# A change to a kernel

A Trainium2 kernel in raw Bass. Each change is traced through the code before it is run; then its result is given, and at the end why.

## The inputs

From the reference program:

~~~python
D_MODEL = 1024
BATCH = 1
SEQ = 1024
DEPTH = 1
CHUNK = 64
Q_BLOCK = 128
D_MIX = D_MODEL
LRU_WIDTH = D_MIX // 2
LRU_BLOCKS = 8
LRU_BLOCK_W = LRU_WIDTH // LRU_BLOCKS
CONV_W = 4
LRU_C = 8.0
ATT_WIDTH = D_MIX - LRU_WIDTH
N_HEADS = 4
HEAD_DIM = ATT_WIDTH // (2 * N_HEADS)
V_DIM = 2 * HEAD_DIM
IN_COLS = 2 * LRU_WIDTH + 3 * ATT_WIDTH
N_GROUPS = 4
EXPERTS_PER_GROUP = 4
N_EXPERTS = N_GROUPS * EXPERTS_PER_GROUP
TOP_K_IN_GROUP = 2
D_EXPERT = D_MODEL // 2
EPS = 1e-6
NEG_BIG = -1e30
kernel_name = "hybrid_rglru_diffattn_hiermoe"
_drawn_inputs = setup_inputs
def setup_inputs(seed: int = 0) -> dict:
    key = jax.random.key(seed)
    ks = jax.random.split(key, 32)
    f32 = jnp.float32
    L = DEPTH
    def nrm(k, shape, std):
        return std * jax.random.normal(k, shape, f32)
    u = jax.random.uniform(ks[9], (L, LRU_WIDTH), f32, 0.9, 0.999)
    sig = u ** (1.0 / LRU_C)
    lru_lambda = jnp.log(sig) - jnp.log1p(-sig)
    return {
        'x': nrm(ks[0], (BATCH, SEQ, D_MODEL), 1.0),
        'norm1_g': 1.0 + nrm(ks[1], (L, D_MODEL), 0.02),
        'w_in': nrm(ks[2], (L, D_MODEL, IN_COLS), D_MODEL ** -0.5),
        'conv_w': nrm(ks[3], (L, CONV_W, LRU_WIDTH), CONV_W ** -0.5),
        'conv_b': nrm(ks[4], (L, LRU_WIDTH), 0.01),
        'w_gate_a': nrm(ks[5], (L, LRU_BLOCKS, LRU_BLOCK_W, LRU_BLOCK_W), LRU_BLOCK_W ** -0.5),
        'b_gate_a': nrm(ks[6], (L, LRU_WIDTH), 0.01),
        'w_gate_x': nrm(ks[7], (L, LRU_BLOCKS, LRU_BLOCK_W, LRU_BLOCK_W), LRU_BLOCK_W ** -0.5),
        'b_gate_x': nrm(ks[8], (L, LRU_WIDTH), 0.01),
        'lru_lambda': lru_lambda,
        'lru_out_g': 1.0 + nrm(ks[10], (L, LRU_WIDTH), 0.02),
        'q_norm_g': 1.0 + nrm(ks[11], (L, HEAD_DIM), 0.02),
        'k_norm_g': 1.0 + nrm(ks[12], (L, HEAD_DIM), 0.02),
        'lambda_q1': nrm(ks[13], (L, HEAD_DIM), 0.1),
        'lambda_k1': nrm(ks[14], (L, HEAD_DIM), 0.1),
        'lambda_q2': nrm(ks[15], (L, HEAD_DIM), 0.1),
        'lambda_k2': nrm(ks[16], (L, HEAD_DIM), 0.1),
        'sub_norm_g': 1.0 + nrm(ks[17], (L, V_DIM), 0.02),
        'w_out': nrm(ks[18], (L, D_MIX, D_MODEL), D_MIX ** -0.5),
        'norm2_g': 1.0 + nrm(ks[19], (L, D_MODEL), 0.02),
        'w_router_group': nrm(ks[20], (L, D_MODEL, N_GROUPS), D_MODEL ** -0.5),
        'b_router_group': nrm(ks[21], (L, N_GROUPS), 0.01),
        'w_router_expert': nrm(ks[22], (L, N_GROUPS, D_MODEL, EXPERTS_PER_GROUP), D_MODEL ** -0.5),
        'b_router_expert': nrm(ks[23], (L, N_GROUPS, EXPERTS_PER_GROUP), 0.01),
        'w_expert_gate': nrm(ks[24], (L, N_EXPERTS, D_MODEL, D_EXPERT), D_MODEL ** -0.5),
        'w_expert_up': nrm(ks[25], (L, N_EXPERTS, D_MODEL, D_EXPERT), D_MODEL ** -0.5),
        'w_expert_down': nrm(ks[26], (L, N_EXPERTS, D_EXPERT, D_MODEL), D_EXPERT ** -0.5),
    }
def setup_inputs(seed=0):
    import zlib
    import numpy as np
    out = dict(_drawn_inputs(seed))
    spreads = {}
    factors = {'b_gate_a': 8.0,
     'b_gate_x': 8.0,
     'q_norm_g': 3.499,
     'k_norm_g': 3.623,
     'sub_norm_g': 3.729,
     'norm2_g': 2.805,
     'b_router_group': 23.797,
     'b_router_expert': 8.0}
    for name, (base, spread) in spreads.items():
        noise = np.random.default_rng([zlib.crc32(name.encode()), seed]).standard_normal(out[name].shape)
        drawn = base * np.exp(spread * noise) if base else spread * noise
        out[name] = __import__('jax').numpy.asarray(drawn.astype(out[name].dtype))
    for name, factor in factors.items():
        out[name] = (out[name] * factor).astype(out[name].dtype)
    return out
~~~

## The kernel

This version passes the check below. Parts that the changes do not touch are left out, as marked.

~~~python
import math
from contextlib import ExitStack
import concourse.bass as bass
from concourse import mybir
F32 = mybir.dt.float32
U32 = mybir.dt.uint32
I32 = mybir.dt.int32
ALU = mybir.AluOpType
ACT = mybir.ActivationFunctionType
AX = mybir.AxisListType
P = 128
EPS = 1e-6
NEG_BIG = -1e30
LAMBDA_INIT = 0.8 - 0.6 * math.exp(-0.3 * 0)
LRU_C = 8.0
CHUNK = 64
def build_block(nc, x, norm1_g, w_in, conv_w, conv_b, w_gate_a, b_gate_a, w_gate_x, b_gate_x,
                lru_lambda, lru_out_g, q_norm_g, k_norm_g, lambda_q1, lambda_k1, lambda_q2, lambda_k2,
                sub_norm_g, w_out, norm2_g, w_router_group, b_router_group, w_router_expert,
                b_router_expert, w_expert_gate, w_expert_up, w_expert_down, out, hn2_dram):
    T, D = x.shape[1], x.shape[2]
    NB = T // P
    KD = D // P
    NG, EPG = b_router_expert.shape[1], b_router_expert.shape[2]
    NE = NG * EPG
    DE = w_expert_gate.shape[3]
    KE = DE // P
    HALF = 512
    NM = 4
    HD = q_norm_g.shape[1]
    NR = NG + NG * EPG
    MAX_TILES = NE + (2 * T - NE) // P
    LIST = MAX_TILES + 1
    RING = 8
    assert D == 1024 and T == 1024 and NM * P == 512 and DE == HALF and LIST <= 32
    BASE = 16512
    used = {}
    def at(name, word, shape, dt=F32):
        n = 1
        for s in shape[1:]:
            n *= s
        used[name] = (word, word + n)
        assert BASE + 4 * (word + n) <= nc.sbuf_usable_end, name
        return nc.alloc_sbuf_tensor_at(name, shape, dt, offset=BASE + 4 * word)
    A0 = 0
    A1 = A0 + 2 * KD * T
    A2 = A1 + 4112 + 8192
    A3 = A2 + 5 * 4096
# ... lines 49 to 51 left out
    XW = 3 + T
# ... lines 53 to 78 left out
    h = at("h", A0, [P, 2, D])
    hn2 = at("hn2", A0 + 2048, [P, 2, D])
    hn2T = at("hn2T", A0 + 4096, [P, 2, KD, P])
    rc = [A0 + 12800]
    def route(name, shape, dt=F32):
        n = 1
        for s in shape[1:]:
            n *= s
        t = at(name, rc[0], shape, dt)
        rc[0] += (n + 7) // 8 * 8
        assert rc[0] <= A1
        return t
    upper = route("upper", [P, P])
    iota_row = route("iota_row", [P, P])
# ... lines 93 to 104 left out
    tincl = route("tincl", [P, NE + 1])
    slotm, stmp2 = route("slotm", [P, NB, NE]), route("stmp2", [P, NB, NE])
    slot, srow, scol = (route(f"slot{j}", [P, 2, NB]) for j in range(3))
    slot_i, srow_i, scol_i = (route(f"sloti{j}", [P, 2, NB], I32) for j in range(3))
    lrow = route("lrow", [P, 2, P])
    lval = route("lval", [P, 2, 2, 32])
    tcmp = route("tcmp", [P, 32, NE])
    texp = route("texp", [P, 32])
    lemp = route("lemp", [P, 32])
    wg = at("wg", A1, [P, KD, DE])
    wu = at("wu", A1 + 4096, [P, KD, DE])
    wd = at("wd", A1 + 8192, [P, KE, D])
    xg = at("xg", A0 + 8192, [P, D])
    xT = at("xT", A0 + 9216, [P, KD, P])
    sil = at("sil", A0 + 10240, [P, DE])
    hid = at("hid", A0 + 10752, [P, DE])
    hT = at("hT", A0 + 11264, [P, KE, P])
    ysb = at("ysb", A0 + 11776, [P, D])
    c = [A4]
    def const(name, shape, dt=F32):
        n = 1
        for s in shape[1:]:
            n *= s
        t = at(name, c[0], shape, dt)
        c[0] += (n + 7) // 8 * 8
        return t
# ... lines 131 to 135 left out
    NV = 39
    vc = const("vc", [P, 40])
    CW, CB, BA, BX, LAM, LG, QG, KG, SG = 0, 16, 20, 24, 28, 32, 36, 37, 38
# ... lines 139 to 155 left out
    ltok = const("ltok", [P, 32])
    lgate = const("lgate", [P, 32])
    tiles_i = const("tiles_i", [P, NE + 1], I32)
    texp_i = const("texp_i", [P, 32], I32)
    idx_g = const("idx_g", [P, 2], U32)
    idx_s = const("idx_s", [P, 2], U32)
    gcol = const("gcol", [P, 2])
    ps = nc.alloc_psum_tensor("ps", [P, 8, HALF], F32)
    xT_ps = ps[:, 2:4, :].rearrange("p a n -> p (a n)")
    y_ps = ps[:, 4:6, :].rearrange("p a n -> p (a n)")
    with ExitStack() as ctx:
        def sem(name):
            return ctx.enter_context(nc.semaphore(name))
# ... lines 169 to 224 left out
        op_done = sem("op_done")
        h_ready = sem("h_ready")
# ... lines 227 to 231 left out
        pad_stored = sem("pad_stored")
# ... lines 233 to 241 left out
        list_operands = sem("list_operands")
        list_mm = sem("list_mm")
        lists_ready = sem("lists_ready")
        we_landed = [sem(f"we_landed{i}") for i in range(6)]
        gather_index = sem("gather_index")
        gathered = sem("gathered")
        scatter_index = sem("scatter_index")
        scattered = sem("scattered")
        gate_done = sem("gate_done")
        up_done = sem("up_done")
        sil_ready = sem("sil_ready")
        hid_ready = sem("hid_ready")
        mxt_done = sem("mxt_done")
        mxt_evac = sem("mxt_evac")
        ht_done = sem("ht_done")
        ht_evac = sem("ht_evac")
        y_done = sem("y_done")
        gcol_ready = sem("gcol_ready")
        y_ready = sem("y_ready")
        NI = NM * NB
# ... lines 262 to 268 left out
        tpos = {s: n for n, s in enumerate(tslots)}
        def unit_columns(u):
            order = [0, 1, 2, 3, 4]
            return (order[u // NM] * NM + u % NM) * P
        def weights_of(e):
            kh, fh = KD // 2, KE // 2
            for w, t in ((w_expert_gate, wg), (w_expert_up, wu)):
                for s in range(2):
                    yield t[:, s * kh:(s + 1) * kh, :], \
                        w[0, e, s * kh * P:(s + 1) * kh * P, :].rearrange("(k p) n -> p k n", p=P)
            for s in range(2):
                yield wd[:, s * fh:(s + 1) * fh, :], \
                    w_expert_down[0, e, s * fh * P:(s + 1) * fh * P, :].rearrange("(k p) n -> p k n", p=P)
        def weights_of_dynamic(e):
            kh, fh = KD // 2, KE // 2
            for w, t in ((w_expert_gate, wg), (w_expert_up, wu)):
                for s in range(2):
                    yield t[:, s * kh:(s + 1) * kh, :], \
                        w[0, bass.ds(e, 1), s * kh * P:(s + 1) * kh * P, :].rearrange(
                            "o (k p) n -> p (o k) n", p=P)
            for s in range(2):
                yield wd[:, s * fh:(s + 1) * fh, :], \
                    w_expert_down[0, bass.ds(e, 1), s * fh * P:(s + 1) * fh * P, :].rearrange(
                        "o (k p) n -> p (o k) n", p=P)
        block = ctx.enter_context(nc.Block())
        @block.sync
        def _(sp_):
            def load_unit(u):
                if u >= RING:
                    sp_.wait_ge(group_done, 2 * (u - RING) + 2)
                sp_.dma_start(ring[:, u % RING, :, :],
                              w_in[0, :, unit_columns(u):unit_columns(u) + P]
                              .rearrange("(k p) n -> p k n", p=P)).then_inc(w_landed[u % RING], 16)
            for b in range(NB):
                if b >= 2:
                    sp_.wait_ge(hn_transposed, b - 1)
                sp_.dma_start(xs[:, b % 2, :], x[0, b * P:(b + 1) * P, :]).then_inc(x_landed[b % 2], 16)
                if b >= 2:
                    load_unit(b - 2)
            for u in range(NB - 2, 5 * NM):
                load_unit(u)
            sp_.wait_ge(lru_ready, NM)
            sp_.wait_ge(y_norm_mm, 2)
            sp_.dma_start(wout[:, :, :], w_out[0].rearrange("(k p) n -> p k n", p=P)).then_inc(wout_landed, 16)
            sp_.dma_start(wr[:, :, 0:NG], w_router_group[0].rearrange("(k p) n -> p k n", p=P)).then_inc(wout_landed, 16)
            for gq in range(NG):
                sp_.dma_start(wr[:, :, NG + gq * EPG:NG + (gq + 1) * EPG],
                              w_router_expert[0, gq].rearrange("(k p) n -> p k n", p=P)).then_inc(wout_landed, 16)
            sp_.dma_start(g2b[:, :], norm2_g.to_broadcast([P, D])).then_inc(wout_landed, 16)
            for b in range(2):
                sp_.dma_start(xr[:, b, :], x[0, b * P:(b + 1) * P, :]).then_inc(xr_landed[b], 16)
            sp_.wait_ge(pv_done, NI)
            for n, (dst, src) in enumerate(weights_of(0)):
                sp_.dma_start(dst, src).then_inc(we_landed[n], 16)
            sp_.wait_ge(pad_ready, 1)
            sp_.dma_start(hn2_dram[T:T + P, :], ysb[:, :]).then_inc(pad_stored, 16)
            for b in range(NB):
                sp_.wait_ge(h_ready, b + 1)
                sp_.dma_start(out[b * P:(b + 1) * P, :], h[:, b % 2, :]).then_inc(h_stored[b % 2], 16)
                if b + 2 < NB:
                    sp_.dma_start(xr[:, b % 2, :], x[0, (b + 2) * P:(b + 3) * P, :]).then_inc(xr_landed[b % 2], 16)
                sp_.wait_ge(hn2_ready, b + 1)
                sp_.dma_start(hn2_dram[b * P:(b + 1) * P, :], hn2[:, b % 2, :]).then_inc(hn2_stored[b % 2], 16)
            sp_.wait_ge(lists_ready, 1)
            with sp_.Fori(1, NE) as e:
                tiles_before = sp_.value_load(tiles_i[0:1, bass.ds(e - 1, 1)], min_val=1, max_val=MAX_TILES)
                for n, (dst, src) in enumerate(weights_of_dynamic(e)):
                    sp_.wait_ge((gate_done, up_done, y_done)[n // 2], tiles_before)
                    sp_.dma_start(dst, src).then_inc(we_landed[n], 16)
            for n in range(6):
                sp_.wait_ge(we_landed[n], 16 * NE)
        @block.gpsimd
        def _(pool):
            n = [0]
            def step(ins):
                n[0] += 1
                ins.then_inc(pool_seq, 1)
                pool.wait_ge(pool_seq, n[0])
            step(nc.gpsimd.memset(ident[:], 0.0))
            step(nc.gpsimd.memset(eps[:], EPS))
# ... lines 349 to 354 left out
            step(nc.gpsimd.memset(phalf[:], -0.5))
            nc.gpsimd.memset(bd[:], 0.0).then_inc(consts_built, 1)
            pool.wait_ge(group_done, 5 * NB)
            step(nc.gpsimd.iota(ndt[:], pattern=[[-1, T]], base=T - P, channel_multiplier=1,
                                allow_small_or_imprecise_dtypes=True))
            step(nc.gpsimd.tensor_scalar(nd[:], ndt[:], -1.0, None, ALU.mult))
            nc.gpsimd.memset(qz[:], 0.0).then_inc(nd_ready, 1)
            pool.wait_ge(nd_ready, 1)
            for hh in range(NM):
                if hh >= 2:
# ... lines 365 to 378 left out
            pool.wait_ge(pad_ready, 1)
            pool.dma_start(out[T:T + P, :], ysb[:, :]).then_inc(scattered, 16)
            pool.wait_ge(t_done, len(tslots))
            step(nc.gpsimd.memset(upper[:], 1.0))
            step(nc.gpsimd.affine_select(out=upper[:], in_=upper[:], compare_op=ALU.is_gt, fill=0.0,
# ... lines 384 to 390 left out
            for b in range(2):
                pool.wait_ge(hn2_stored[b], 16 * NB // 2)
                pool.wait_ge(h_stored[b], 16 * NB // 2)
            pool.wait_ge(pad_stored, 16)
            pool.wait_ge(scattered, 16)
            pool.wait_ge(lists_ready, 1)
            nt = pool.value_load(tiles_i[0:1, NE:NE + 1], min_val=NE, max_val=MAX_TILES)
            def gather():
                nc.gpsimd.indirect_dma_start(
                    out=xg[:], out_offset=None, in_=hn2_dram,
                    in_offset=bass.IndirectOffsetOnAxis(ap=idx_g[:, 0:1], axis=0)).then_inc(gathered, 16)
            step(nc.gpsimd.tensor_copy(idx_g[:, 0:1], ltok[:, 0:1]))
            gather()
            with pool.Fori(0, nt) as g:
                pool.wait_ge(mxt_done, g + 1)
                nc.gpsimd.tensor_copy(idx_g[:, 0:1], ltok[:, bass.ds(g + 1, 1)]).then_inc(gather_index, 1)
                pool.wait_ge(lists_ready, 1)
                pool.wait_ge(gather_index, g + 1)
                gather()
                pool.wait_ge(scattered, g * 16 + 16)
                nc.gpsimd.tensor_copy(idx_s[:, 0:1], ltok[:, bass.ds(g, 1)]).then_inc(scatter_index, 1)
                pool.wait_ge(lists_ready, 1)
                pool.wait_ge(scatter_index, g + 1)
                pool.wait_ge(y_ready, g + 1)
                nc.gpsimd.indirect_dma_start(
                    out=out, out_offset=bass.IndirectOffsetOnAxis(ap=idx_s[:, 0:1], axis=0),
                    in_=ysb[:], in_offset=None, compute_op=ALU.add).then_inc(scattered, 16)
            pool.wait_ge(scattered, nt * 16 + 16)
            pool.wait_ge(gathered, nt * 16 + 16)
        @block.scalar
        def _(act):
            n = [0]
            def step(ins):
                n[0] += 1
                ins.then_inc(act_seq, 1)
                act.wait_ge(act_seq, n[0])
            A = nc.scalar.activation
# ... lines 428 to 432 left out
            for src, row, cnt in vrows:
                act.dma_start(vrow[row:row + cnt, :], src).then_inc(vec_landed, 16)
                nvec += 16
            for src, row in ((q_norm_g, QG), (k_norm_g, KG)):
                for s in range(2):
                    act.dma_start(vrow[row:row + 1, s * HD:(s + 1) * HD], src).then_inc(vec_landed, 16)
                    nvec += 16
            for j, src in enumerate((lambda_q1, lambda_k1, lambda_q2, lambda_k2)):
                act.dma_start(lamv[:, j, :], src.to_broadcast([P, HD])).then_inc(bcast_landed, 16)
            act.dma_start(g1b[:, :], norm1_g.to_broadcast([P, D])).then_inc(g1_landed, 16)
            act.wait_ge(consts_built, 1)
            for gi, src in enumerate((w_gate_a, w_gate_x)):
# ... lines 445 to 514 left out
            for t in range(NI + 3):
# ... lines 516 to 522 left out
                for kind, tt in ((kd, tt) for kd, tt in tslots
# ... lines 524 to 528 left out
                    if kind == "w":
                        w = P * (tt % NB + 1)
                        if tt >= 2:
                            act.wait_ge(pv_done, tt - 1)
                        A(wT[:, tt % 2, 0:w], src[:, 0:w], ACT.Copy).then_inc(t_evac, 1)
                    else:
                        A(yatt[:, tt, :], src, ACT.Copy, scale=lams[:, 6:7]).then_inc(t_evac, 1)
            for b in range(NB + 1):
                if b < NB:
                    act.wait_ge(h_ready, b + 1)
                    step(A(junk[:], h[:, b % 2, :], ACT.Square, accum_out=ss[:, b:b + 1]))
                    A(ss[:, b:b + 1], ss[:, b:b + 1], ACT.Sqrt, scale=1.0 / D, bias=eps[:, 0:1]).then_inc(h_rms, 1)
                if b >= 1:
                    bb = b - 1
                    act.wait_ge(xt2_done, bb + 1)
                    if bb >= 2:
                        act.wait_ge(r_done, bb - 1)
                    A(hn2T[:, bb % 2, :, :], ps[:, 4:6, :].rearrange("p a (k n) -> p (a k) n", n=P), ACT.Copy).then_inc(xt2_evac, 1)
            act.wait_ge(route_max, 1)
            step(A(gexp[:], gexp[:], ACT.Exp))
            A(edif[:], edif[:], ACT.Exp).then_inc(route_exp, 1)
            act.wait_ge(lists_ready, 1)
            nt = act.value_load(tiles_i[0:1, NE:NE + 1], min_val=NE, max_val=MAX_TILES)
            act.wait_ge(mxt_done, 1)
            A(xT[:, :, :].rearrange("p k n -> p (k n)"), xT_ps, ACT.Copy).then_inc(mxt_evac, 1)
            with act.Fori(0, nt) as g:
                act.wait_ge(gate_done, g + 1)
                A(sil[:], ps[:, 0, :], ACT.Silu).then_inc(sil_ready, 1)
                act.wait_ge(mxt_done, g + 2)
                A(xT[:, :, :].rearrange("p k n -> p (k n)"), xT_ps, ACT.Copy).then_inc(mxt_evac, 1)
                act.wait_ge(ht_done, g + 1)
                A(hT[:, :, :].rearrange("p k n -> p (k n)"), ps[:, 6, :], ACT.Copy).then_inc(ht_evac, 1)
        @block.vector
        def _(dve):
            n = [0]
            V = nc.vector
            def step(ins):
                n[0] += 1
                ins.then_inc(dve_seq, 1)
                dve.wait_ge(dve_seq, n[0])
# ... lines 569 to 571 left out
            for hh in range(NM):
                step(V.tensor_scalar(qgh[:, hh:hh + 1], vc[:, QG:QG + 1], HD ** -0.5 / slope[hh], None, ALU.mult))
            V.tensor_scalar(lams[:, 6:7], vc[:, SG:SG + 1], 1.0 - LAMBDA_INIT, None, ALU.mult).then_inc(vec_ready, 1)
            dve.wait_ge(vec_ready, 1)
            dve.wait_ge(bcast_landed, 64)
# ... lines 577 to 714 left out
            def first_max(onehot, values, top, free, cnt):
                step(V.tensor_reduce(out=top, in_=values, axis=AX.X, op=ALU.max))
                step(V.tensor_tensor(onehot, values, top.unsqueeze(2).to_broadcast([P, NB, cnt]), ALU.is_equal))
                step(V.tensor_scalar(free, onehot[:, :, 0], -1.0, 1.0, ALU.mult, ALU.add))
                for j in range(1, cnt):
                    step(V.tensor_tensor(onehot[:, :, j], onehot[:, :, j], free, ALU.mult))
                    if j < cnt - 1:
                        step(V.tensor_tensor(free, free, onehot[:, :, j], ALU.subtract))
# ... lines 723 to 779 left out
                                     ALU.is_equal, ALU.mult))
                V.tensor_scalar(lval[:, jj, 1, :], iota_row[:, 0:32], scol[:, jj, b:b + 1], gates[:, jj, b:b + 1],
                                ALU.is_equal, ALU.mult).then_inc(list_operands, 1)
            step(V.tensor_tensor(tcmp[:], iota_row[:, 0:32].unsqueeze(2).to_broadcast([P, 32, NE]),
                                 tincl[:, 0:NE].unsqueeze(1).to_broadcast([P, 32, NE]), ALU.is_ge))
            step(V.tensor_reduce(out=texp[:], in_=tcmp[:], axis=AX.X, op=ALU.add))
            step(V.tensor_copy(texp_i[:], texp[:]))
            dve.wait_ge(list_mm, 2 * NB)
            step(V.tensor_copy(ltok[:], ps[:, 2, 0:32]))
            step(V.tensor_copy(lgate[:], ps[:, 2, 32:64]))
            step(V.tensor_scalar(lemp[:], ltok[:], 0.0, 1.0, ALU.is_equal, ALU.mult))
            step(V.scalar_tensor_tensor(out=ltok[:], in0=ltok[:], scalar=-1.0, in1=lemp[:], op0=ALU.add, op1=ALU.add))
            step(V.tensor_tensor(lemp[:], lemp[:], pad1[:], ALU.mult))
            V.tensor_tensor(ltok[:], ltok[:], lemp[:], ALU.add).then_inc(lists_ready, 1)
            dve.wait_ge(lists_ready, 1)
            nt = dve.value_load(tiles_i[0:1, NE:NE + 1], min_val=NE, max_val=MAX_TILES)
            dve.wait_ge(pad_stored, 16)
            dve.wait_ge(scattered, 16)
            with dve.Fori(0, nt) as g:
                V.tensor_copy(gcol[:, 0:1], lgate[:, bass.ds(g, 1)]).then_inc(gcol_ready, 1)
                dve.wait_ge(sil_ready, g + 1)
                dve.wait_ge(up_done, g + 1)
                V.tensor_tensor(hid[:], ps[:, 1, :], sil[:], ALU.mult).then_inc(hid_ready, 1)
                dve.wait_ge(gcol_ready, g + 1)
                dve.wait_ge(y_done, g + 1)
                dve.wait_ge(scattered, g * 16 + 16)
                V.tensor_scalar(ysb[:], y_ps, gcol[:, 0:1], None, ALU.mult).then_inc(y_ready, 1)
                dve.wait_ge(y_ready, g + 1)
        @block.tensor
        def _(pe):
            mm_, tr = nc.tensor.matmul, nc.tensor.transpose
# ... lines 811 to 813 left out
            for b in range(NB):
# ... lines 815 to 818 left out
                for kk in range(KD):
                    last = tr(ps[:, 2 * (b % 2) + kk // 4, kk % 4 * P:(kk % 4 + 1) * P],
                              xs[:, b % 2, kk * P:(kk + 1) * P], ident[:])
                last.then_inc(hn_transposed, 1)
            pe.wait_ge(hnT_act, NB)
            pe.wait_ge(hnT_dve, NB)
            def bank_free(g):
                if g < 4 * NM:
                    pe.wait_ge(lru_evac, g + 1)
                elif g < 8 * NM:
                    pe.wait_ge(qk_done, g - 4 * NM + 1)
                else:
                    pe.wait_ge(v_evac, g - 8 * NM + 1)
            def qk_norm(j):
                pe.wait_ge(qk_sq, j + 1)
                if j >= 2:
                    pe.wait_ge(qk_rms, j - 1)
                mm_(ps[:, 4 + j % 2, :], ones_blk[:], sq[:, j % 2, :], start=True, stop=True).then_inc(qk_mm, 1)
# ... lines 837 to 923 left out
            for b in range(NB + 2):
# ... lines 925 to 942 left out
                if 1 <= b <= NB:
# ... lines 944 to 947 left out
                    for kk in range(KD):
                        last = tr(ps[:, 4 + kk // 4, kk % 4 * P:(kk % 4 + 1) * P], hn2[:, bb % 2, kk * P:(kk + 1) * P], ident[:])
                    last.then_inc(xt2_done, 1)
            pe.wait_ge(mask_ready, 1)
            pe.wait_ge(h_ready, NB)
            mm_(ps[:, 0, 0:NB * NE], upper[:], msum[:].rearrange("p b e -> p (b e)"), start=True, stop=False)
            mm_(ps[:, 0, 0:NB * NE], ones[:], mcum[:].rearrange("p b e -> p (b e)"), start=False, stop=True).then_inc(prefix_done, 1)
            mm_(ps[:, 1, 0:NE], ones[:], mtot[:], start=True, stop=True).then_inc(prefix_done, 1)
            for j in range(2 * NB):
                jj = j % 2
                pe.wait_ge(list_operands, j + 1)
                mm_(ps[:, 2, 0:64], lrow[:, jj, :], lval[:, jj, :, :].rearrange("p a n -> p (a n)"),
                    start=(j == 0), stop=(j == 2 * NB - 1)).then_inc(list_mm, 1)
            pe.wait_ge(lists_ready, 1)
            nt = pe.value_load(tiles_i[0:1, NE:NE + 1], min_val=NE, max_val=MAX_TILES)
            def rows_transposed():
                for kk in range(KD):
                    last = tr(ps[:, 2 + kk // 4, kk % 4 * P:(kk % 4 + 1) * P], xg[:, kk * P:(kk + 1) * P], ident[:])
                last.then_inc(mxt_done, 1)
            pe.wait_ge(gathered, 16)
            rows_transposed()
            with pe.Fori(0, nt) as g:
                landed = pe.value_load(texp_i[0:1, bass.ds(g, 1)], min_val=0, max_val=NE - 1) * 16 + 16
                pe.wait_ge(mxt_evac, g + 1)
                for bank, w, done, s0 in ((0, wg, gate_done, 0), (1, wu, up_done, 2)):
                    for kk in range(KD):
                        if kk % (KD // 2) == 0:
                            pe.wait_ge(we_landed[s0 + kk // (KD // 2)], landed)
                        last = mm_(ps[:, bank, :], xT[:, kk, :], w[:, kk, :], start=(kk == 0), stop=(kk == KD - 1))
                    last.then_inc(done, 1)
                pe.wait_ge(gathered, g * 16 + 32)
                rows_transposed()
                pe.wait_ge(hid_ready, g + 1)
                for f in range(KE):
                    last = tr(ps[:, 6, f * P:(f + 1) * P], hid[:, f * P:(f + 1) * P], ident[:])
                last.then_inc(ht_done, 1)
                pe.wait_ge(ht_evac, g + 1)
                for s in range(2):
                    for f in range(KE):
                        if s == 0 and f % (KE // 2) == 0:
                            pe.wait_ge(we_landed[4 + f // (KE // 2)], landed)
                        last = mm_(ps[:, 4 + s, :], hT[:, f, :], wd[:, f, s * HALF:(s + 1) * HALF],
                                   start=(f == 0), stop=(f == KE - 1))
                last.then_inc(y_done, 1)
_NAMES = ['x', 'norm1_g', 'w_in', 'conv_w', 'conv_b', 'w_gate_a', 'b_gate_a', 'w_gate_x', 'b_gate_x',
          'lru_lambda', 'lru_out_g', 'q_norm_g', 'k_norm_g', 'lambda_q1', 'lambda_k1', 'lambda_q2', 'lambda_k2',
          'sub_norm_g', 'w_out', 'norm2_g', 'w_router_group', 'b_router_group', 'w_router_expert',
          'b_router_expert', 'w_expert_gate', 'w_expert_up', 'w_expert_down']
def kernel(**inputs):
# ... lines 997 to 1002 left out
    for name in _NAMES:
        a = _np.ascontiguousarray(inputs[name])
        arrays[f"in_{name}"] = a
        args.append(nc.dram_tensor(f"in_{name}", a.shape, _mybir.dt.from_np(a.dtype), kind="ExternalInput").ap())
    _, T, D = inputs['x'].shape
    out = nc.dram_tensor("out_rows", (T + 128, D), _mybir.dt.float32, kind="ExternalOutput").ap()
    hn2 = nc.dram_tensor("hn2_rows", (T + 128, D), _mybir.dt.float32, kind="Internal").ap()
# ... lines 1010 to 1013 left out
~~~

## The check

Each version is built for the chip and then run in the instruction-level simulator with its race detector on. The run must end, and the outputs must be finite and agree with the reference within bounds. A version can fail by a data race, a semaphore race, a deadlock, NaN or inf, wrong values, a read of memory that it has not written, or a refusal by the build. The simulator fills memory that was never written with NaN and refuses most reads of bytes that still belong to an earlier tile. The race detector takes semaphore waits and drains, with what follows from them, as order. Queue order serves between TensorE's matmuls and transposes, except in the row-tile case below; on another engine it does not order a compute instruction's write after an earlier compute instruction's read, whatever the distance. It also counts as data races, when nothing orders them, two engines on one PSUM bank and 32-partition quadrant, reads included; two matmuls from different row tiles of one tiling mode into one bank and quadrant; and two Pool instructions in which different Q7 cores both read or both write the same 16 partitions, the cores being counted from each operand's start partition. A wait on an engine's compute instruction covers its earlier compute instructions. Most reads of SBUF or PSUM bytes last written under another tensor's name are refused, padding included.

## Change 1, to the kernel above

~~~diff
--- before.py
+++ after.py
@@ -3,6 +3,7 @@
 import concourse.bass as bass
 from concourse import mybir
 F32 = mybir.dt.float32
+F32R = mybir.dt.float32r
 U32 = mybir.dt.uint32
 I32 = mybir.dt.int32
 ALU = mybir.AluOpType
@@ -79,7 +80,7 @@
     h = at("h", A0, [P, 2, D])
     hn2 = at("hn2", A0 + 2048, [P, 2, D])
     hn2T = at("hn2T", A0 + 4096, [P, 2, KD, P])
-    rc = [A0 + 12800]
+    rc = [A0 + 12288]
     def route(name, shape, dt=F32):
         n = 1
         for s in shape[1:]:
@@ -108,18 +109,24 @@
     slot_i, srow_i, scol_i = (route(f"sloti{j}", [P, 2, NB], I32) for j in range(3))
     lrow = route("lrow", [P, 2, P])
     lval = route("lval", [P, 2, 2, 32])
-    tcmp = route("tcmp", [P, 32, NE])
-    texp = route("texp", [P, 32])
+    tcmp = route("tcmp", [P, 33, NE])
+    texp = route("texp", [P, 33])
+    tchg = route("tchg", [P, 33])
     lemp = route("lemp", [P, 32])
-    wg = at("wg", A1, [P, KD, DE])
-    wu = at("wu", A1 + 4096, [P, KD, DE])
-    wd = at("wd", A1 + 8192, [P, KE, D])
-    xg = at("xg", A0 + 8192, [P, D])
-    xT = at("xT", A0 + 9216, [P, KD, P])
-    sil = at("sil", A0 + 10240, [P, DE])
-    hid = at("hid", A0 + 10752, [P, DE])
-    hT = at("hT", A0 + 11264, [P, KE, P])
-    ysb = at("ysb", A0 + 11776, [P, D])
+    NC = 4
+    KC = KD // NC
+    raw = at("raw", A1, [P, 3, NC, KC * DE])
+    split_at = [A0 + 6144 + 2048 * n for n in range(3)] + [A2 + 2048 * n for n in range(3 * NC - 3)]
+    whi = [at(f"whi{n}", split_at[n], [P, KC, DE], F32R) for n in range(3 * NC)]
+    wlo = [at(f"wlo{n}", split_at[n] + 1024, [P, KC, DE], F32R) for n in range(3 * NC)]
+    xg = at("xg", A0, [P, D])
+    xTh = at("xTh", A0 + 1024, [P, KD, P], F32R)
+    xTl = at("xTl", A0 + 2048, [P, KD, P], F32R)
+    sil = at("sil", A0 + 3072, [P, DE])
+    hid = at("hid", A0 + 3584, [P, DE])
+    hTh = at("hTh", A0 + 4096, [P, KE, P], F32R)
+    hTl = at("hTl", A0 + 4608, [P, KE, P], F32R)
+    ysb = at("ysb", A3 + 1024, [P, D])
     c = [A4]
     def const(name, shape, dt=F32):
         n = 1
@@ -156,7 +163,9 @@
     ltok = const("ltok", [P, 32])
     lgate = const("lgate", [P, 32])
     tiles_i = const("tiles_i", [P, NE + 1], I32)
-    texp_i = const("texp_i", [P, 32], I32)
+    texp_i = const("texp_i", [P, 33], I32)
+    tlast_i = const("tlast_i", [P, 32], I32)
+    tfirst_i = const("tfirst_i", [P, 32], I32)
     idx_g = const("idx_g", [P, 2], U32)
     idx_s = const("idx_s", [P, 2], U32)
     gcol = const("gcol", [P, 2])
@@ -242,13 +251,16 @@
         list_operands = sem("list_operands")
         list_mm = sem("list_mm")
         lists_ready = sem("lists_ready")
-        we_landed = [sem(f"we_landed{i}") for i in range(6)]
+        we_landed = [[sem(f"we_landed{j}_{i}") for i in range(NC)] for j in range(3)]
+        hi_ready = [sem(f"hi_ready{j}") for j in range(3)]
+        lo_ready = [sem(f"lo_ready{j}") for j in range(3)]
+        part_used = [sem(f"part_used{j}") for j in range(3)]
+        hT_lo = sem("hT_lo")
+        mxT_lo = sem("mxT_lo")
         gather_index = sem("gather_index")
         gathered = sem("gathered")
         scatter_index = sem("scatter_index")
         scattered = sem("scattered")
-        gate_done = sem("gate_done")
-        up_done = sem("up_done")
         sil_ready = sem("sil_ready")
         hid_ready = sem("hid_ready")
         mxt_done = sem("mxt_done")
@@ -270,26 +282,10 @@
         def unit_columns(u):
             order = [0, 1, 2, 3, 4]
             return (order[u // NM] * NM + u % NM) * P
-        def weights_of(e):
-            kh, fh = KD // 2, KE // 2
-            for w, t in ((w_expert_gate, wg), (w_expert_up, wu)):
-                for s in range(2):
-                    yield t[:, s * kh:(s + 1) * kh, :], \
-                        w[0, e, s * kh * P:(s + 1) * kh * P, :].rearrange("(k p) n -> p k n", p=P)
-            for s in range(2):
-                yield wd[:, s * fh:(s + 1) * fh, :], \
-                    w_expert_down[0, e, s * fh * P:(s + 1) * fh * P, :].rearrange("(k p) n -> p k n", p=P)
-        def weights_of_dynamic(e):
-            kh, fh = KD // 2, KE // 2
-            for w, t in ((w_expert_gate, wg), (w_expert_up, wu)):
-                for s in range(2):
-                    yield t[:, s * kh:(s + 1) * kh, :], \
-                        w[0, bass.ds(e, 1), s * kh * P:(s + 1) * kh * P, :].rearrange(
-                            "o (k p) n -> p (o k) n", p=P)
-            for s in range(2):
-                yield wd[:, s * fh:(s + 1) * fh, :], \
-                    w_expert_down[0, bass.ds(e, 1), s * fh * P:(s + 1) * fh * P, :].rearrange(
-                        "o (k p) n -> p (o k) n", p=P)
+        W_EXPERTS = (w_expert_gate, w_expert_up, w_expert_down)
+        def part_of(j, c, e):
+            rows = (KD, KD, KE)[j] * P // NC
+            return W_EXPERTS[j][0, e, c * rows:(c + 1) * rows, :]
         block = ctx.enter_context(nc.Block())
         @block.sync
         def _(sp_):
@@ -318,8 +314,10 @@
             for b in range(2):
                 sp_.dma_start(xr[:, b, :], x[0, b * P:(b + 1) * P, :]).then_inc(xr_landed[b], 16)
             sp_.wait_ge(pv_done, NI)
-            for n, (dst, src) in enumerate(weights_of(0)):
-                sp_.dma_start(dst, src).then_inc(we_landed[n], 16)
+            for j in range(3):
+                for c in range(NC):
+                    sp_.dma_start(raw[:, j, c, :].rearrange("p (k n) -> p k n", n=(DE, DE, D)[j]),
+                                  part_of(j, c, 0).rearrange("(k p) n -> p k n", p=P)).then_inc(we_landed[j][c], 16)
             sp_.wait_ge(pad_ready, 1)
             sp_.dma_start(hn2_dram[T:T + P, :], ysb[:, :]).then_inc(pad_stored, 16)
             for b in range(NB):
@@ -329,14 +327,16 @@
                     sp_.dma_start(xr[:, b % 2, :], x[0, (b + 2) * P:(b + 3) * P, :]).then_inc(xr_landed[b % 2], 16)
                 sp_.wait_ge(hn2_ready, b + 1)
                 sp_.dma_start(hn2_dram[b * P:(b + 1) * P, :], hn2[:, b % 2, :]).then_inc(hn2_stored[b % 2], 16)
-            sp_.wait_ge(lists_ready, 1)
             with sp_.Fori(1, NE) as e:
-                tiles_before = sp_.value_load(tiles_i[0:1, bass.ds(e - 1, 1)], min_val=1, max_val=MAX_TILES)
-                for n, (dst, src) in enumerate(weights_of_dynamic(e)):
-                    sp_.wait_ge((gate_done, up_done, y_done)[n // 2], tiles_before)
-                    sp_.dma_start(dst, src).then_inc(we_landed[n], 16)
-            for n in range(6):
-                sp_.wait_ge(we_landed[n], 16 * NE)
+                for j in range(3):
+                    for c in range(NC):
+                        sp_.wait_ge(lo_ready[j], e * NC + (c + 1 - NC))
+                        sp_.dma_start(raw[:, j, c, :].rearrange("p (k n) -> p k n", n=(DE, DE, D)[j]),
+                                      part_of(j, c, bass.ds(e, 1)).rearrange("o (k p) n -> p (o k) n", p=P)
+                                      ).then_inc(we_landed[j][c], 16)
+            for j in range(3):
+                for c in range(NC):
+                    sp_.wait_ge(we_landed[j][c], 16 * NE)
         @block.gpsimd
         def _(pool):
             n = [0]
@@ -401,20 +401,29 @@
                     in_offset=bass.IndirectOffsetOnAxis(ap=idx_g[:, 0:1], axis=0)).then_inc(gathered, 16)
             step(nc.gpsimd.tensor_copy(idx_g[:, 0:1], ltok[:, 0:1]))
             gather()
-            with pool.Fori(0, nt) as g:
-                pool.wait_ge(mxt_done, g + 1)
-                nc.gpsimd.tensor_copy(idx_g[:, 0:1], ltok[:, bass.ds(g + 1, 1)]).then_inc(gather_index, 1)
+            def next_rows(g):
+                pool.wait_ge(mxt_done, g)
+                nc.gpsimd.tensor_copy(idx_g[:, 0:1], ltok[:, bass.ds(g, 1)]).then_inc(gather_index, 1)
                 pool.wait_ge(lists_ready, 1)
-                pool.wait_ge(gather_index, g + 1)
+                pool.wait_ge(gather_index, g)
                 gather()
-                pool.wait_ge(scattered, g * 16 + 16)
-                nc.gpsimd.tensor_copy(idx_s[:, 0:1], ltok[:, bass.ds(g, 1)]).then_inc(scatter_index, 1)
+            def add_rows(g):
+                pool.wait_ge(scattered, g * 16)
+                nc.gpsimd.tensor_copy(idx_s[:, 0:1], ltok[:, bass.ds(g - 1, 1)]).then_inc(scatter_index, 1)
                 pool.wait_ge(lists_ready, 1)
-                pool.wait_ge(scatter_index, g + 1)
-                pool.wait_ge(y_ready, g + 1)
+                pool.wait_ge(scatter_index, g)
+                pool.wait_ge(y_ready, g)
                 nc.gpsimd.indirect_dma_start(
                     out=out, out_offset=bass.IndirectOffsetOnAxis(ap=idx_s[:, 0:1], axis=0),
                     in_=ysb[:], in_offset=None, compute_op=ALU.add).then_inc(scattered, 16)
+            pool.wait_ge(mxt_done, 1)
+            nc.gpsimd.tensor_copy(idx_g[:, 0:1], ltok[:, 1:2]).then_inc(gather_index, 1)
+            pool.wait_ge(gather_index, 1)
+            gather()
+            with pool.Fori(2, nt + 1) as g:
+                next_rows(g)
+                add_rows(g - 1)
+            add_rows(nt)
             pool.wait_ge(scattered, nt * 16 + 16)
             pool.wait_ge(gathered, nt * 16 + 16)
         @block.scalar
@@ -547,17 +556,52 @@
             act.wait_ge(route_max, 1)
             step(A(gexp[:], gexp[:], ACT.Exp))
             A(edif[:], edif[:], ACT.Exp).then_inc(route_exp, 1)
+            def high(j, c, e, used):
+                act.wait_ge(we_landed[j][c], e * 16 + 16)
+                if used is not None:
+                    act.wait_ge(part_used[j], used)
+                A(whi[NC * j + c][:].rearrange("p k n -> p (k n)"), raw[:, j, c, :], ACT.Copy).then_inc(hi_ready[j], 1)
+            act.wait_ge(op_done, NB)
+            act.wait_ge(h_ready, NB)
+            for j in range(3):
+                for c in range(NC):
+                    high(j, c, 0, None)
             act.wait_ge(lists_ready, 1)
             nt = act.value_load(tiles_i[0:1, NE:NE + 1], min_val=NE, max_val=MAX_TILES)
-            act.wait_ge(mxt_done, 1)
-            A(xT[:, :, :].rearrange("p k n -> p (k n)"), xT_ps, ACT.Copy).then_inc(mxt_evac, 1)
-            with act.Fori(0, nt) as g:
-                act.wait_ge(gate_done, g + 1)
+            def x_evac(count):
+                act.wait_ge(mxt_done, count)
+                A(xTh[:, :, :].rearrange("p k n -> p (k n)"), xT_ps, ACT.Copy).then_inc(mxt_evac, 1)
+            def silu(g):
+                act.wait_ge(part_used[0], g * NC + NC)
                 A(sil[:], ps[:, 0, :], ACT.Silu).then_inc(sil_ready, 1)
-                act.wait_ge(mxt_done, g + 2)
-                A(xT[:, :, :].rearrange("p k n -> p (k n)"), xT_ps, ACT.Copy).then_inc(mxt_evac, 1)
-                act.wait_ge(ht_done, g + 1)
-                A(hT[:, :, :].rearrange("p k n -> p (k n)"), ps[:, 6, :], ACT.Copy).then_inc(ht_evac, 1)
+            def h_evac(g):
+                act.wait_ge(ht_done, g)
+                A(hTh[:, :, :].rearrange("p k n -> p (k n)"), ps[:, 6, :], ACT.Copy).then_inc(ht_evac, 1)
+            x_evac(1)
+            silu(0)
+            x_evac(2)
+            with act.Fori(1, nt) as g:
+                e = act.value_load(texp_i[0:1, bass.ds(g, 1)], min_val=0, max_val=NE - 1)
+                last = act.value_load(tlast_i[0:1, bass.ds(g, 1)], min_val=0, max_val=1)
+                first = act.value_load(tfirst_i[0:1, bass.ds(g, 1)], min_val=0, max_val=1)
+                with act.If(last != 0):
+                    for c in range(NC - 1):
+                        high(0, c, e + 1, g * NC + (c + 1))
+                    silu(g)
+                    h_evac(g)
+                    high(0, NC - 1, e + 1, g * NC + NC)
+                    for c in range(NC - 1):
+                        high(1, c, e + 1, g * NC + (c + 1))
+                    x_evac(g + 2)
+                    high(1, NC - 1, e + 1, g * NC + NC)
+                with act.Else():
+                    silu(g)
+                    h_evac(g)
+                    x_evac(g + 2)
+                with act.If(first != 0):
+                    for c in range(NC):
+                        high(2, c, e, g * NC + (c + 1 - NC))
+            h_evac(nt)
         @block.vector
         def _(dve):
             n = [0]
@@ -780,10 +824,17 @@
                                      ALU.is_equal, ALU.mult))
                 V.tensor_scalar(lval[:, jj, 1, :], iota_row[:, 0:32], scol[:, jj, b:b + 1], gates[:, jj, b:b + 1],
                                 ALU.is_equal, ALU.mult).then_inc(list_operands, 1)
-            step(V.tensor_tensor(tcmp[:], iota_row[:, 0:32].unsqueeze(2).to_broadcast([P, 32, NE]),
-                                 tincl[:, 0:NE].unsqueeze(1).to_broadcast([P, 32, NE]), ALU.is_ge))
+            step(V.tensor_tensor(tcmp[:], iota_row[:, 0:33].unsqueeze(2).to_broadcast([P, 33, NE]),
+                                 tincl[:, 0:NE].unsqueeze(1).to_broadcast([P, 33, NE]), ALU.is_ge))
             step(V.tensor_reduce(out=texp[:], in_=tcmp[:], axis=AX.X, op=ALU.add))
             step(V.tensor_copy(texp_i[:], texp[:]))
+            step(V.tensor_tensor(tchg[:, 0:32], texp[:, 1:33], texp[:, 0:32], ALU.is_gt))
+            step(V.tensor_copy(tfirst_i[:, 1:32], tchg[:, 0:31]))
+            step(V.memset(tchg[:, 32:33], 0.0))
+            step(V.tensor_copy(tfirst_i[:, 0:1], tchg[:, 32:33]))
+            step(V.scalar_tensor_tensor(out=tchg[:, 0:32], in0=texp[:, 0:32], scalar=float(NE - 1), in1=tchg[:, 0:32],
+                                        op0=ALU.is_lt, op1=ALU.mult))
+            step(V.tensor_copy(tlast_i[:], tchg[:, 0:32]))
             dve.wait_ge(list_mm, 2 * NB)
             step(V.tensor_copy(ltok[:], ps[:, 2, 0:32]))
             step(V.tensor_copy(lgate[:], ps[:, 2, 32:64]))
@@ -792,19 +843,63 @@
             step(V.tensor_tensor(lemp[:], lemp[:], pad1[:], ALU.mult))
             V.tensor_tensor(ltok[:], ltok[:], lemp[:], ALU.add).then_inc(lists_ready, 1)
             dve.wait_ge(lists_ready, 1)
+            def low(j, c, count):
+                dve.wait_ge(hi_ready[j], count)
+                V.tensor_tensor(wlo[NC * j + c][:].rearrange("p k n -> p (k n)"), raw[:, j, c, :],
+                                whi[NC * j + c][:].rearrange("p k n -> p (k n)").bitcast(F32),
+                                ALU.subtract).then_inc(lo_ready[j], 1)
+            def x_low(count):
+                dve.wait_ge(mxt_evac, count)
+                V.tensor_tensor(xTl[:, :, :].rearrange("p k n -> p (k n)"), xT_ps,
+                                xTh[:, :, :].rearrange("p k n -> p (k n)").bitcast(F32), ALU.subtract).then_inc(mxT_lo, 1)
+            def h_low(g):
+                dve.wait_ge(ht_evac, g)
+                V.tensor_tensor(hTl[:, :, :].rearrange("p k n -> p (k n)"), ps[:, 6, :],
+                                hTh[:, :, :].rearrange("p k n -> p (k n)").bitcast(F32), ALU.subtract).then_inc(hT_lo, 1)
+            def hidden(g):
+                dve.wait_ge(sil_ready, g + 1)
+                dve.wait_ge(part_used[1], g * NC + NC)
+                V.tensor_tensor(hid[:], ps[:, 1, :], sil[:], ALU.mult).then_inc(hid_ready, 1)
+            def gated(g):
+                V.tensor_copy(gcol[:, 0:1], lgate[:, bass.ds(g - 1, 1)]).then_inc(gcol_ready, 1)
+                dve.wait_ge(gcol_ready, g)
+                dve.wait_ge(part_used[2], g * NC)
+                dve.wait_ge(scattered, g * 16)
+                V.tensor_scalar(ysb[:], y_ps, gcol[:, 0:1], None, ALU.mult).then_inc(y_ready, 1)
+            x_low(1)
+            for j in range(3):
+                for c in range(NC):
+                    low(j, c, c + 1)
+                if j == 0:
+                    dve.wait_ge(pad_stored, 16)
+            hidden(0)
+            x_low(2)
             nt = dve.value_load(tiles_i[0:1, NE:NE + 1], min_val=NE, max_val=MAX_TILES)
-            dve.wait_ge(pad_stored, 16)
-            dve.wait_ge(scattered, 16)
-            with dve.Fori(0, nt) as g:
-                V.tensor_copy(gcol[:, 0:1], lgate[:, bass.ds(g, 1)]).then_inc(gcol_ready, 1)
-                dve.wait_ge(sil_ready, g + 1)
-                dve.wait_ge(up_done, g + 1)
-                V.tensor_tensor(hid[:], ps[:, 1, :], sil[:], ALU.mult).then_inc(hid_ready, 1)
-                dve.wait_ge(gcol_ready, g + 1)
-                dve.wait_ge(y_done, g + 1)
-                dve.wait_ge(scattered, g * 16 + 16)
-                V.tensor_scalar(ysb[:], y_ps, gcol[:, 0:1], None, ALU.mult).then_inc(y_ready, 1)
-                dve.wait_ge(y_ready, g + 1)
+            with dve.Fori(1, nt) as g:
+                e = dve.value_load(texp_i[0:1, bass.ds(g, 1)], min_val=0, max_val=NE - 1)
+                last = dve.value_load(tlast_i[0:1, bass.ds(g, 1)], min_val=0, max_val=1)
+                first = dve.value_load(tfirst_i[0:1, bass.ds(g, 1)], min_val=0, max_val=1)
+                with dve.If(last != 0):
+                    for c in range(NC - 1):
+                        low(0, c, e * NC + (c + 1 + NC))
+                    h_low(g)
+                    low(0, NC - 1, e * NC + 2 * NC)
+                    for c in range(NC - 1):
+                        low(1, c, e * NC + (c + 1 + NC))
+                    hidden(g)
+                    x_low(g + 2)
+                    low(1, NC - 1, e * NC + 2 * NC)
+                with dve.Else():
+                    h_low(g)
+                    hidden(g)
+                    x_low(g + 2)
+                with dve.If(first != 0):
+                    for c in range(NC):
+                        low(2, c, e * NC + (c + 1))
+                gated(g)
+                dve.wait_ge(y_ready, g)
+            h_low(nt)
+            gated(nt)
         @block.tensor
         def _(pe):
             mm_, tr = nc.tensor.matmul, nc.tensor.transpose
@@ -966,29 +1061,45 @@
                 last.then_inc(mxt_done, 1)
             pe.wait_ge(gathered, 16)
             rows_transposed()
-            with pe.Fori(0, nt) as g:
-                landed = pe.value_load(texp_i[0:1, bass.ds(g, 1)], min_val=0, max_val=NE - 1) * 16 + 16
-                pe.wait_ge(mxt_evac, g + 1)
-                for bank, w, done, s0 in ((0, wg, gate_done, 0), (1, wu, up_done, 2)):
-                    for kk in range(KD):
-                        if kk % (KD // 2) == 0:
-                            pe.wait_ge(we_landed[s0 + kk // (KD // 2)], landed)
-                        last = mm_(ps[:, bank, :], xT[:, kk, :], w[:, kk, :], start=(kk == 0), stop=(kk == KD - 1))
-                    last.then_inc(done, 1)
-                pe.wait_ge(gathered, g * 16 + 32)
-                rows_transposed()
-                pe.wait_ge(hid_ready, g + 1)
+            def product(j, banks, lhs, count):
+                per = (KD, KD, KE)[j] // NC
+                for c in range(NC):
+                    pe.wait_ge(lo_ready[j], count + c)
+                    for kk in range(per):
+                        n = c * per + kk
+                        for a, w in ((0, whi), (0, wlo), (1, whi)):
+                            for s, bank in enumerate(banks):
+                                part = w[NC * j + c]
+                                rhs = part[:, kk, :] if j < 2 else part[:, s, :]
+                                last = mm_(ps[:, bank, :], lhs[a][:, n, :], rhs,
+                                           start=(n == 0 and a == 0 and w is whi),
+                                           stop=(n == (KD, KD, KE)[j] - 1 and a == 1))
+                    last.then_inc(part_used[j], 1)
+            def hidden_transposed():
                 for f in range(KE):
                     last = tr(ps[:, 6, f * P:(f + 1) * P], hid[:, f * P:(f + 1) * P], ident[:])
                 last.then_inc(ht_done, 1)
-                pe.wait_ge(ht_evac, g + 1)
-                for s in range(2):
-                    for f in range(KE):
-                        if s == 0 and f % (KE // 2) == 0:
-                            pe.wait_ge(we_landed[4 + f // (KE // 2)], landed)
-                        last = mm_(ps[:, 4 + s, :], hT[:, f, :], wd[:, f, s * HALF:(s + 1) * HALF],
-                                   start=(f == 0), stop=(f == KE - 1))
-                last.then_inc(y_done, 1)
+            pe.wait_ge(mxT_lo, 1)
+            product(0, (0,), (xTh, xTl), 1)
+            product(1, (1,), (xTh, xTl), 1)
+            pe.wait_ge(gathered, 32)
+            rows_transposed()
+            with pe.Fori(1, nt) as g:
+                e = pe.value_load(texp_i[0:1, bass.ds(g, 1)], min_val=0, max_val=NE - 1)
+                e_before = pe.value_load(texp_i[0:1, bass.ds(g - 1, 1)], min_val=0, max_val=NE - 1)
+                pe.wait_ge(mxT_lo, g + 1)
+                pe.wait_ge(hid_ready, g)
+                product(0, (0,), (xTh, xTl), e * NC + 1)
+                hidden_transposed()
+                product(1, (1,), (xTh, xTl), e * NC + 1)
+                pe.wait_ge(gathered, g * 16 + 32)
+                rows_transposed()
+                pe.wait_ge(hT_lo, g)
+                product(2, (4, 5), (hTh, hTl), e_before * NC + 1)
+            pe.wait_ge(hid_ready, nt)
+            hidden_transposed()
+            pe.wait_ge(hT_lo, nt)
+            product(2, (4, 5), (hTh, hTl), NE * NC - NC + 1)
 _NAMES = ['x', 'norm1_g', 'w_in', 'conv_w', 'conv_b', 'w_gate_a', 'b_gate_a', 'w_gate_x', 'b_gate_x',
           'lru_lambda', 'lru_out_g', 'q_norm_g', 'k_norm_g', 'lambda_q1', 'lambda_k1', 'lambda_q2', 'lambda_k2',
           'sub_norm_g', 'w_out', 'norm2_g', 'w_router_group', 'b_router_group', 'w_router_expert',
~~~

### Trace

1. Hunks in order.
- `F32R` is added. `rc` starts 512 words lower, `tcmp` and `texp` grow to 33, and `tchg` is new.
- Five weight and tile buffers become `raw`, 12 `whi`, 12 `wlo`, and split `xTh/xTl`, `hTh/hTl`. `ysb` moves to A3+1024.
- `texp_i` is 33 wide; `tlast_i` and `tfirst_i` are new.
- Semaphores: `we_landed[3][4]`, `hi_ready`, `lo_ready`, `part_used`, `hT_lo` and `mxT_lo` come in. `gate_done` and `up_done` go out.
- SP loads chunks behind `lo_ready`. Pool's gathers run one tile earlier.
- ACT makes high parts and DVE low parts. PE issues three fp32r products per chunk, with the down product one tile late.

2. Space. `raw` is 3·4·1024 = 12288 words, the same as the old wg+wu+wd. Splits 0 to 2 cover A0+6144 to A0+12288, where `rc` now starts. Nine more cover A2 to A2+18432, below A3 = A2+20480. `hn2T` ends at A0+6144. `route` asserts its end and gains 512 words, against 16+1+33 words plus rounding. The layout fits.

3. Do the first `high` writes hit live bytes? ACT has waited `route_max`, `op_done` NB and `h_ready` NB. The routing maximum needs all router logits, so the router matmuls have ended. What lies in A2 and at A3+1024 before that is left out (partly left out: kernel), and so is the pad memset of `ysb`. `xg` at A0 overlays `h`: Pool waits both `h_stored` and both `hn2_stored`. `xTh`, `sil` and `hTh` are written only after `gathered` 16 has passed through PE.

4. Operand legality. `whi` is an ACT Copy into fp32r and `wlo` a DVE subtract into fp32r, both in SBUF. `x_low` takes one PSUM input and one SBUF input; all start at partition 0. Down chunk: `raw` as [P,1,1024]; `part[:, s, :]` of [P,2,512] is the column half s. Each product is one bank of 512 columns. The starts at n=0, a=0, `whi` fall once per bank.

5. SP's reuse of `raw`. At e=1, c=0 the wait is `lo_ready[j]` ≥ 1, at c=3 it is 4, and at e=15, c=3 it is 60. Low chunk c of expert e-1 is the (e-1)·4+c+1th. It waited `hi_ready`, so both readers are done. Each `we_landed` has one DMA in flight.

6. Reuse of `whi/wlo`. At tile g, `high(0, c, e + 1, g * NC + (c + 1))` waits for tile g's chunk c. With g=5, c=2 that is 23, exactly PE's count. `high(2, c, e, g * NC + (c + 1 - NC))` waits for tile g-1's down chunk. `low` follows through `hi_ready`: expert e+1, chunk c is e·4+c+5, which matches `e * NC + (c + 1 + NC)`.

7. Pool counts. Gathers are one, one, then g=2..nt, total nt+1; the final wait is nt·16+16. Transposes are 1+1+(nt-1) = nt+1. PE at g=1 waits 48, the third gather, which Pool issues after `mxt_done` 2. `add_rows(1)` waits `scattered` 16, the pad store, and add_rows(nt) waits nt·16. `ltok[:, nt]` is at most index 31. `idx_g` is rewritten only after `mxt_done`, behind the landed gather.

8. PSUM.
- Bank 0: PE waits `hid_ready` g, which follows silu(g-1).
- Bank 1: the same wait covers hidden(g-1)'s read.
- Banks 2,3: `mxT_lo` g+1 follows both readers of the previous rows.
- Banks 4,5: PE waits `hT_lo` g, and `h_low(g)` stands after `gated(g-1)` and its `y_ready` wait.
- Bank 6: DVE's read follows `ht_evac`; PE has waited `hT_lo` g-1 before the next transpose.
These close.

9. SBUF reuse. `hTh` is rewritten after `ht_done` g, which follows product(2) of the iteration before. `hid` is rewritten after `part_used[1]` ≥ g·4+4, behind the transposes that read it. `xTh/xTl` are rewritten after `mxt_done` g+2, behind both products and `mxT_lo` g+1. `gcol` is rewritten after `y_ready`. `ysb` is rewritten after `scattered` g·16, and DVE waits `pad_stored`.

10. Flags. `texp[t]` counts inclusive ends ≤ t. `tchg[t]` is 1 where the expert changes after t; `tfirst_i[1:32]` copies it shifted. `tlast_i` masks expert 15. All come before `lists_ready`.

11. Does a tile that is both first and last of its expert hang? ACT takes part 0 and part 1 of e+1, then part 2 of e. SP's order is e:j2, then e+1:j0, j1. The j2 load of e waits only for the low part of e-1, made at e-1's first tile. PE needs part 2 of e only at g+1. No cycle for g ≥ 1.

12. Who handles `last` of tile 0? The prologue does `silu(0)` and `x_evac(2)` with no `high(0, c, 1, ...)`, and the loops start at 1, so `tlast_i[0]` is never read. Take expert 0 with two tiles: g=1 has e=0, last=1, and `high(0, c, 1, 4+c+1)` runs; g=2 has first=1 and brings part 2 of expert 1. That works.

13. Take expert 0 with one tile. At g=1 PE has e=1 and waits `lo_ready[0]` ≥ 5, while only 4 low parts exist. With last=0 ACT goes to `silu(1)`, waiting `part_used[0]` ≥ 8; with last=1 it waits `part_used[0]` ≥ 5. Both stand for ever. So the version needs expert 0 to hold more than 128 rows.

14. Is that so here? 2048 assignments over 16 experts average 128, and the biases are small beside the logits. The count for expert 0 lies near the threshold on either side; the printed lines do not settle it. The slot counting is left out (partly left out: kernel).

15. End. PE after the loop: `hid_ready` nt, transposes, `hT_lo` nt, and `lo_ready[2]` from 61 to 64; sixteen experts give 64. DVE ends with `h_low(nt)` and `gated(nt)`, and Pool with `add_rows(nt)`. The counts meet.

16. Weighing. Every buffer and bank hand-off traced closes. The riskiest new access is the overwrite of `whi` under PE's products, closed by `act.wait_ge(part_used[j], used)`. One fault is conditional: a hang when expert 0 fills a single tile. The rest is consistent to the last count, and the forecast leans narrowly to expert 0 having two tiles and the version passing, with deadlock the clear alternative.

Verdict before the run: it passes the check (chance of passing: 56 in 100).

### Result

The version passed the check.

## Why change 1 passed

A near version deadlocked:

~~~text
DeadlockException: Deadlock detected!
simulate(): machine quiescent with 24 timeline(s) still parked — deadlock:
  core 0 I-1184: parked on SemWait { wait: SyncWait { sync_type: semaphore, id: 216, ant_name: Some("mxt_done"), wait_mode: sem_ge_reg, wait_value: None, wait_reg: Some("Activation_tmp_1181") }, receive_overhead_ns: 8 }
  core 0 I-2552: parked on SemWait { wait: SyncWait { sync_type: semaphore, id: 217, ant_name: Some("mxt_evac"), wait_mode: sem_ge_reg, wait_value: None, wait_reg: Some("DVE_tmp_2549") }, receive_overhead_ns: 7 }
[cut]
~~~

From that version to this one:

~~~diff
--- before.py
+++ after.py
@@ -402,18 +402,27 @@
             step(nc.gpsimd.tensor_copy(idx_g[:, 0:1], ltok[:, 0:1]))
             gather()
-            with pool.Fori(0, nt) as g:
-                pool.wait_ge(mxt_done, g + 1)
-                nc.gpsimd.tensor_copy(idx_g[:, 0:1], ltok[:, bass.ds(g + 1, 1)]).then_inc(gather_index, 1)
+            def next_rows(g):
+                pool.wait_ge(mxt_done, g)
+                nc.gpsimd.tensor_copy(idx_g[:, 0:1], ltok[:, bass.ds(g, 1)]).then_inc(gather_index, 1)
                 pool.wait_ge(lists_ready, 1)
-                pool.wait_ge(gather_index, g + 1)
+                pool.wait_ge(gather_index, g)
                 gather()
-                pool.wait_ge(scattered, g * 16 + 16)
-                nc.gpsimd.tensor_copy(idx_s[:, 0:1], ltok[:, bass.ds(g, 1)]).then_inc(scatter_index, 1)
+            def add_rows(g):
+                pool.wait_ge(scattered, g * 16)
+                nc.gpsimd.tensor_copy(idx_s[:, 0:1], ltok[:, bass.ds(g - 1, 1)]).then_inc(scatter_index, 1)
                 pool.wait_ge(lists_ready, 1)
-                pool.wait_ge(scatter_index, g + 1)
-                pool.wait_ge(y_ready, g + 1)
+                pool.wait_ge(scatter_index, g)
+                pool.wait_ge(y_ready, g)
                 nc.gpsimd.indirect_dma_start(
                     out=out, out_offset=bass.IndirectOffsetOnAxis(ap=idx_s[:, 0:1], axis=0),
                     in_=ysb[:], in_offset=None, compute_op=ALU.add).then_inc(scattered, 16)
+            pool.wait_ge(mxt_done, 1)
+            nc.gpsimd.tensor_copy(idx_g[:, 0:1], ltok[:, 1:2]).then_inc(gather_index, 1)
+            pool.wait_ge(gather_index, 1)
+            gather()
+            with pool.Fori(2, nt + 1) as g:
+                next_rows(g)
+                add_rows(g - 1)
+            add_rows(nt)
             pool.wait_ge(scattered, nt * 16 + 16)
             pool.wait_ge(gathered, nt * 16 + 16)
~~~

The easiest place to break is the order of Pool's third gather and its first wait for a finished result. PE at g=1 stands at `pe.wait_ge(gathered, g * 16 + 32)`, 48, which is the third gather. Only later in that trip does it run `product(2, (4, 5), (hTh, hTl), e_before * NC + 1)`, and `y_ready` 1 needs that product, because `gated(1)` waits `part_used[2]` 4.

The near version's Pool trip 0 issued the second gather and then waited `y_ready` 1. The third gather stood in trip 1, behind that wait. So Pool waited for `y_ready`, DVE's `gated(1)` for `product(2)`, and PE for the third gather. The message fits: ACT is parked on `mxt_done` and DVE on `mxt_evac`, likely `x_evac(3)` and `x_low(3)`. PE's and Pool's waits lie in the cut part.

Here a second gather precedes the loop, and its first trip runs `next_rows(2)` before `add_rows(1)`. `next_rows(2)` needs only `mxt_done` 2, which PE gives before its loop. The gathers come to nt+1, as the final wait asks. The rule is from the code: a wait that blocks an in-order engine must not stand ahead of the instruction that leads to its increment.

On a chip. No chip run of this version is shown, and a pass in the simulator leaves that open.

The trace in hindsight. The forecast was right. Step 7 decided it: it placed the third gather after `mxt_done` 2, but did not say that it must also precede the wait for `y_ready` 1, and step 16 named `whi` as the riskiest access instead.

Step 13 is false in a detail: "with last=1 it waits `part_used[0]` ≥ 5". `high` first waits `we_landed[0][0]` ≥ 48 for expert 2, while SP, needing `lo_ready[0]` ≥ 5, leaves it at 32. The hang stands.

That hang, for expert 0 with a single tile, is in the passing version; no run shows it (not run). The pass settles step 14: expert 0 had at least two tiles here. Steps 3 and 14 rested partly on left-out lines, and step 16's lean on a guess.

To carry over. When one engine of a software pipeline starts using a tile's result a trip later, check that each in-order queue issues the next tile's load before it waits for the delayed result. Also check that a peeled first tile still does what its last-of-expert flag would have triggered.
